# A change to a kernel

A Trainium2 kernel in Tile. Each change is traced through the code before it is run; then its result is given, and at the end why.

## The inputs

From the reference program:

~~~python
D_MODEL = 1024
BATCH = 1
SEQ = 1024
DEPTH = 1
HEAD_DIM = 64
POOL_WIDTH = D_MODEL // 4
POOL_WINDOWS = (2, 4, 8, 16)
POOL_GROUPS = len(POOL_WINDOWS)
POOL_GROUP_DIM = POOL_WIDTH // POOL_GROUPS
ATTN_WIDTH = D_MODEL - POOL_WIDTH
ATTN_HEADS = ATTN_WIDTH // HEAD_DIM
DILATION_CFG = ((128, 1), (512, 4), (2048, 16))
N_DIL = len(DILATION_CFG)
HEADS_PER_DIL = ATTN_HEADS // N_DIL
ATTN_OUT_WIDTH = HEADS_PER_DIL * HEAD_DIM
IN_PROJ_WIDTH = POOL_WIDTH + 3 * ATTN_WIDTH
OUT_PROJ_WIDTH = POOL_WIDTH + ATTN_OUT_WIDTH
ROT_DIM = HEAD_DIM // 4
ROPE_THETA = 500000.0
D_FF = 11 * D_MODEL // 4
CONV_WIDTH = 3
BLOCK = 128
NORM_EPS = 1e-6
N_MOD = 6
kernel_name = "hybrid_pool_dilated_attn_convffn_block"
_drawn_inputs = setup_inputs
def setup_inputs(seed: int = 0) -> dict:
    key = jax.random.key(seed)
    ks = jax.random.split(key, 20)
    f32 = jnp.float32
    nrm = lambda k, shape, s: jax.random.normal(k, shape, f32) * s
    L = DEPTH
    return {
        "x": nrm(ks[0], (BATCH, SEQ, D_MODEL), 1.0),
        "c": nrm(ks[1], (BATCH, D_MODEL), 1.0),
        "positions": jnp.broadcast_to(jnp.arange(SEQ, dtype=jnp.int32), (BATCH, SEQ)),
        "w_ada": nrm(ks[2], (L, D_MODEL, N_MOD * D_MODEL), D_MODEL ** -0.5),
        "b_ada": nrm(ks[3], (L, N_MOD * D_MODEL), 0.02),
        "g_pre_mix": 1.0 + nrm(ks[4], (L, D_MODEL), 0.05),
        "g_post_mix": 1.0 + nrm(ks[5], (L, D_MODEL), 0.05),
        "g_pre_ffn": 1.0 + nrm(ks[6], (L, D_MODEL), 0.05),
        "g_post_ffn": 1.0 + nrm(ks[7], (L, D_MODEL), 0.05),
        "w_in": nrm(ks[8], (L, D_MODEL, IN_PROJ_WIDTH), D_MODEL ** -0.5),
        "w_pool": nrm(ks[9], (L, POOL_GROUPS, POOL_GROUP_DIM, POOL_GROUP_DIM), POOL_GROUP_DIM ** -0.5),
        "b_pool": nrm(ks[10], (L, POOL_GROUPS, POOL_GROUP_DIM), 0.02),
        "pool_scale": 1.0 + nrm(ks[11], (L, POOL_WIDTH), 0.05),
        "w_out": nrm(ks[12], (L, OUT_PROJ_WIDTH, D_MODEL), OUT_PROJ_WIDTH ** -0.5),
        "w_up": nrm(ks[13], (L, D_MODEL, 2 * D_FF), D_MODEL ** -0.5),
        "conv_w": nrm(ks[14], (L, CONV_WIDTH, D_FF), CONV_WIDTH ** -0.5),
        "conv_b": nrm(ks[15], (L, D_FF), 0.02),
        "w_down": nrm(ks[16], (L, D_FF, D_MODEL), D_FF ** -0.5),
    }
def setup_inputs(seed=0):
    import zlib
    import numpy as np
    out = dict(_drawn_inputs(seed))
    spreads = {}
    factors = {'b_pool': 5.37, 'conv_b': 7.711}
    for name, (base, spread) in spreads.items():
        noise = np.random.default_rng([zlib.crc32(name.encode()), seed]).standard_normal(out[name].shape)
        drawn = base * np.exp(spread * noise) if base else spread * noise
        out[name] = __import__('jax').numpy.asarray(drawn.astype(out[name].dtype))
    for name, factor in factors.items():
        out[name] = (out[name] * factor).astype(out[name].dtype)
    return out
~~~

## The kernel

This version passes the check below. Parts that the changes do not touch are left out, as marked.

~~~python
from contextlib import ExitStack
import numpy as np
import concourse.bass as bass
import concourse.tile as tile
from concourse import mybir
from concourse._compat import with_exitstack
F32 = mybir.dt.float32
F32R = mybir.dt.float32r
I32 = mybir.dt.int32
AF = mybir.ActivationFunctionType
ALU = mybir.AluOpType
P = 128
S = 1024
D = 1024
NT = S // P
NK = D // P
DFF = 2816
NC_FF = DFF // P
# ... lines 19 to 25 left out
def _two_pi_parts():
    rest, parts = 2.0 * np.pi, []
    for _ in range(4):
        e = np.floor(np.log2(rest)) - 7
        c = np.floor(rest / 2.0**e) * 2.0**e
        parts.append(float(c))
        rest -= c
    parts.append(float(np.float32(rest)))
    return parts
COLS = {}
def _layout():
    at = 0
    for name, n in (
        ("g_pre_mix", 8), ("g_post_mix", 8), ("g_pre_ffn", 8), ("g_post_ffn", 8), ("b_ada", 48), ("c", 8),
        ("b_pool", 2), ("pool_scale", 2), ("conv_b", NC_FF), ("conv_w0", NC_FF), ("conv_w1", NC_FF),
        ("conv_w2", NC_FF), ("freq", 8),
    ):
        COLS[name] = (at, at + n)
        at += n
    return at
NCOL = _layout()
CONST = {}
def _const_layout():
    at = 0
    for name, n in (("ident", P), ("invw", 2), ("invn", 32), ("band", 2 * P), ("pairs", P)):
        CONST[name] = (at, at + n)
        at += n
    return at
NCONST = _const_layout()
LAST_X = (8, 6)
TURN_AT = ((5, 4, 0, 0), (6, 2, 0, 1), (6, 7, 1, 0), (7, 2, 1, 1), (8, 3, 2, 0), (8, 7, 2, 1), (9, 7, 3, 0), (10, 3, 3, 1))
START = "a0 x0 i0 x1 x2 x3 x4 x5 w0 a1 w1 a2 a3 w2 a4 a5 w3 a6 a7 x6 x7 m0"
WARM = (5, 5, 5)
NB = 2
NRM = 6
RT = 3
SPL = 3
MU = 2
LAG_0 = 8
ON_ACT = ((4, 0), (6, 1))
MSPL = 6
MLAG = (20, 48)
# ... lines 68 to 77 stand in the diff
SLOTS = ((2, 3), (4, 5), (0, 1), (6, 7))
LAG_QK, LAG_T, LAG_PV, LAG_AT, LAG_S, LAG_K, GAP = 9, 7, 4, 11, 16, 4, 4
@with_exitstack
def block_kernel(ctx: ExitStack, tc: tile.TileContext, x, pos, cols, rows, consts, w_ada_a, w_ada_b, w_in_u,
                 w_in_p, w_pool, w_out, w_up, w_down, out):
    nc = tc.nc
    cp = ctx.enter_context(tc.tile_pool(name="cp", bufs=1))
    sp = ctx.enter_context(tc.tile_pool(name="sp", bufs=2))
    rp = ctx.enter_context(tc.tile_pool(name="rp", bufs=2))
    r1 = ctx.enter_context(tc.tile_pool(name="r1", bufs=1))
    mr = [None]
    r2 = ctx.enter_context(tc.tile_pool(name="r2", bufs=1))
    wp = ctx.enter_context(tc.tile_pool(name="wp", bufs=6))
    pp = ctx.enter_context(tc.tile_pool(name="pp", bufs=1, space=bass.MemoryType.PSUM))
    PS = pp.tile([P, 8, 512], F32, name="PS")
    def bank(b, n=None):
        return PS[:, b, :] if n is None else PS[:, b, :n]
    def copy(eng, o, i):
        if eng is nc.scalar:
            nc.scalar.activation(o, i, AF.Copy)
        else:
            eng.tensor_copy(o, i)
    cst = cp.tile([P, NCONST], F32, name="cst")
    col = cp.tile([P, NCOL], F32, name="col")
    posi = cp.tile([P, NT], I32, name="posi")
    nc.sync.dma_start(col, cols)
# ... lines 104 to 122 left out
    def newton(sd, mean, n=1):
# ... lines 124 to 130 left out
        nc.vector.tensor_scalar(v, v, -0.5, 1.5, op0=ALU.mult, op1=ALU.add)
        return r0, v
    def rsqrt_parts(ssq, sd, n=1):
        return newton(sd, lambda v: nc.vector.tensor_scalar(v, ssq, 1.0 / D, EPS, op0=ALU.mult, op1=ALU.add), n)
# ... lines 135 to 137 left out
    def split(raw, wh, wl, hi_eng=None, lo_eng=None):
        copy(hi_eng or nc.scalar, wh, raw)
        (lo_eng or nc.vector).tensor_tensor(wl, raw, wh.bitcast(F32), ALU.subtract)
    def load_raw(src, n):
        raw = rp.tile([P, n], F32, name="raw", tag="raw")
        nc.sync.dma_start(raw, src)
        return raw
    def load_piece(src, n, lo_eng=None):
        raw = load_raw(src, n)
        wh = wp.tile([P, n], F32R, name="wh", tag="wh")
        wl = wp.tile([P, n], F32R, name="wl", tag="wl")
        split(raw, wh, wl, lo_eng=lo_eng)
        return wh, wl
    xv = x.rearrange("(t p) d -> p t d", p=P)
    def wide(name):
        parts = [r2.tile([P, 2, D], F32, name=f"{name}0", tag="r2a"), r2.tile([P, 2, D], F32, name=f"{name}1", tag="r2b"),
                 r2.tile([P, 4, D], F32, name=f"{name}2", tag="r2c")]
        return [parts[0][:, 0], parts[0][:, 1], parts[1][:, 0], parts[1][:, 1]] + [parts[2][:, i] for i in range(4)]
# ... lines 156 to 169 left out
    hh = r1.tile([P, NK, S], F32R, name="hh", tag="ra")
    hl_ = [r1.tile([P, n, S], F32R, name="hl", tag=t) for n, t in ((4, "rb0"), (2, "rb1"), (2, "rb2"))]
    hl = [hl_[0][:, k] for k in range(4)] + [hl_[i][:, k] for i in (1, 2) for k in range(2)]
    def unit_piece(u, j, lo_eng=None):
        return load_piece(w_in_u[u, :, 2 * j:2 * j + 2, :], 768, lo_eng)
    def load_unit(u):
        return [unit_piece(u, j) for j in range(4)]
    def proj_mm(o, t, ws, k):
        wh, wl = ws[k // 2]
        c0 = (k % 2) * 384
        a, b = hh[:, k, t * P:(t + 1) * P], hl[k][:, t * P:(t + 1) * P]
        nc.tensor.matmul(o, a, wh[:, c0:c0 + 384], start=k == 0, stop=False)
        nc.tensor.matmul(o, a, wl[:, c0:c0 + 384], start=False, stop=False)
        nc.tensor.matmul(o, b, wh[:, c0:c0 + 384], start=False, stop=k == 7)
# ... lines 184 to 190 left out
    def angles():
# ... lines 192 to 194 left out
        nc.vector.tensor_scalar(turns, ang, INV_2PI, MAGIC, op0=ALU.mult, op1=ALU.add)
        nc.vector.tensor_scalar(turns, turns, MAGIC, None, op0=ALU.subtract)
        for part in _two_pi_parts():
            nc.vector.scalar_tensor_tensor(ang, turns, -part, ang, op0=ALU.mult, op1=ALU.add)
# ... lines 199 to 202 left out
        nc.vector.tensor_scalar(cos, cos, -2.0, 1.0, op0=ALU.mult, op1=ALU.add)
# ... lines 204 to 214 left out
    def evac(un, t, b):
        m, j = divmod(t, 2)
        if m not in un.qs:
            un.qs[m] = bq.tile([P, 2, 256], F32, name="qs", tag="qs", bufs=2)
        nc.scalar.activation(un.qs[m][:, j], PS[:, b, 0:256], AF.Copy)
        if un.g == 0:
            nc.vector.tensor_copy(un.V[:, t], PS[:, b, 256:384])
            return
        vs = bq.tile([P, P], F32, name="vs", tag="vs", bufs=3)
        nc.vector.tensor_copy(vs, PS[:, b, 256:384])
        if un.g == 1:
            dst = vscr[1].rearrange("(r n i) c -> n i r c", r=4, n=2)[t // 4, 32 * (t % 4):32 * (t % 4) + 32]
        else:
            dst = vscr[2].rearrange("(r i) c -> i r c", r=16)[8 * t:8 * t + 8]
        nc.sync.dma_start(dst, vs)
    def rope(un, m):
        q4 = un.qs[m].rearrange("p t (a d) -> p t a d", d=HD)
        t1, t2 = q4[:, :, :, 0:8], q4[:, :, :, 8:16]
# ... lines 233 to 235 left out
        nc.vector.tensor_mul(tm[:, 0], t1, cb)
        nc.vector.tensor_mul(tm[:, 1], t2, sb)
        nc.vector.tensor_mul(tm[:, 2], t2, cb)
        nc.vector.tensor_mul(tm[:, 3], t1, sb)
        nc.vector.tensor_sub(t1, tm[:, 0], tm[:, 1])
        nc.vector.tensor_add(t2, tm[:, 2], tm[:, 3])
    un = Unit(0, None)
    with tc.tile_pool(name="st", bufs=2) as st:
        wa, raws = [], []
        def load(what, i):
# ... lines 246 to 251 left out
            elif what == "w":
                raws.append(load_raw(w_in_u[0, :, 2 * i:2 * i + 2, :], 768))
            else:
                w = st.tile([P, 8, 256], F32, name="wa", tag="wa", bufs=3)
                nc.sync.dma_start(w, w_ada_a[i])
                wa.append(w)
# ... lines 258 to 272 left out
        def mods(kc, part):
# ... lines 274 to 280 left out
            for j in ((1,), (2, 3))[part]:
                for i in range(2):
                    kb = 4 * i + j
                    nc.vector.scalar_tensor_tensor(accs[kc][:, i], w[:, kb], cact[:, kb:kb + 1], accs[kc][:, i],
                                                   op0=ALU.mult, op1=ALU.add)
# ... lines 286 to 291 left out
        def columns(kc):
            nc.vector.tensor_scalar(acol[:, kc:kc + 1], PS[:, 7, 257:258], bsc1[:, kc:kc + 1], cl("g_pre_mix", kc),
                                    op0=ALU.add, op1=ALU.mult)
# ... lines 295 to 299 left out
        def warm(n):
            for _ in range(n):
                nc.tensor.matmul(bank(5, P), ones, ones, start=True, stop=True)
# ... lines 303 to 308 left out
        def h_rest(g):
# ... lines 310 to 314 left out
            copy(nc.scalar, hh[:, 4 * g:4 * g + 4, NS * P:], h32)
            return h32
        def l_rest(g, h32):
            for i, o, n in ((0, hl_[0], 4),) if g == 0 else ((0, hl_[1], 2), (2, hl_[2], 2)):
                k = 4 * g + i
                nc.vector.tensor_tensor(o[:, :, NS * P:], h32[:, i:i + n], hh[:, k:k + n, NS * P:].bitcast(F32),
                                        ALU.subtract)
        def piece(j):
            wh = wp.tile([P, 768], F32R, name="wh", tag="wh")
            wl = wp.tile([P, 768], F32R, name="wl", tag="wl")
            split(raws[j], wh, wl)
            ws.append((wh, wl))
        def proj(kc, part, ts_=range(NS)):
            wh, wl = ws[kc // 2]
            cc = slice((kc % 2) * 384, (kc % 2) * 384 + 384)
            for t in ts_:
                if part:
                    nc.tensor.matmul(bank(t, 384), hl[kc][:, t * P:(t + 1) * P], wh[:, cc], start=False, stop=kc == 7)
                else:
                    a = hh[:, kc, t * P:(t + 1) * P]
                    nc.tensor.matmul(bank(t, 384), a, wh[:, cc], start=kc == 0, stop=False)
                    nc.tensor.matmul(bank(t, 384), a, wl[:, cc], start=False, stop=False)
        def h_chunk(kc):
# ... lines 338 to 340 left out
            copy(nc.scalar, hh[:, kc, 0:NS * P], h32)
            return h32
        def low(kc, h32):
            nc.vector.tensor_tensor(hl[kc][:, 0:NS * P], h32, hh[:, kc, 0:NS * P].bitcast(F32), ALU.subtract)
        with tc.manual_schedule(engines={ET.PE, ET.Activation, ET.DVE, ET.Pool}):
            order = START.split()
# ... lines 347 to 352 left out
            loads(order.index("a3"))
# ... lines 354 to 369 left out
            low(0, h32)
            for kc in range(1, NK):
# ... lines 372 to 388 left out
                low(kc, h32)
# ... lines 390 to 397 left out
            for t in range(NS):
# ... lines 399 to 402 left out
                if t < 2:
                    evac(un, t, t)
# ... lines 405 to 410 left out
    def mod_acc(s, hf):
        acc = cp.tile([P, 512], F32, name="macc", tag="macc")
        for kb in range(8):
# ... lines 414 to 417 left out
            else:
                nc.vector.scalar_tensor_tensor(acc, raw, cact2[:, kb:kb + 1], acc, op0=ALU.mult, op1=ALU.add)
        return acc
    def mod_row(s, brow, grow, o, mb, hf, later):
        acc = mod_acc(s, hf)
        sl = slice(hf * 512, (hf + 1) * 512)
        parts = []
        def parted():
            for name in ("mah", "mal"):
                parts.append(mr[0].tile([P, 512], F32R, name=name, tag="mraw", bufs=2))
            split(acc, *parts)
        def fin():
            for i in range(2):
                nc.tensor.matmul(bank(mb), onesr, parts.pop(0), start=i == 0, stop=i == 1)
            for r, op in ((brow, ALU.add), (grow, ALU.mult)):
                rw = mr[0].tile([P, 512], F32, name="mraw", tag="mraw", bufs=2)
                nc.sync.dma_start(rw, rows[r:r + 1, sl].to_broadcast([P, 512]))
                nc.vector.tensor_tensor(o[:, sl], bank(mb) if op == ALU.add else o[:, sl], rw, op)
        later(parted, True)
        later(fin)
    def mod_col(s, mb, hf, use, later):
        acc = mod_acc(s, hf)
        m = bank(mb)
        def fin():
# ... lines 442 to 444 left out
        later(fin)
# ... lines 446 to 451 left out
    class Queue:
        def __init__(self):
            self.slot, self.tasks, self.n, self.flush = 0, [], 0, False
        def at(self, due, fn, ok=None):
            self.n += 1
            self.tasks.append((due, self.n, fn, ok))
        def after(self, lag, fn, ok=None):
            self.at(self.slot + lag, fn, ok)
        def run(self, everything=False):
            self.flush = everything
            while True:
                due = [x for x in sorted(self.tasks, key=lambda x: x[:2])
                       if (everything or x[0] <= self.slot) and (x[3] is None or x[3]())]
                if not due:
                    return
                self.tasks.remove(due[0])
                due[0][2]()
# ... lines 469 to 471 left out
    Q = Queue()
# ... lines 473 to 476 left out
    def y_part(t, hf, i):
        pb, c = y_bank(t), ORDER[i]
        wh, wl = wo[c]
        sl = slice(hf * 512, (hf + 1) * 512)
        a, b = cat[c][0][:, t * P:(t + 1) * P], cat[c][1][:, t * P:(t + 1) * P]
        nc.tensor.matmul(bank(pb + hf), a, wh[:, sl], start=i == 0, stop=False)
        nc.tensor.matmul(bank(pb + hf), a, wl[:, sl], start=False, stop=False)
        nc.tensor.matmul(bank(pb + hf), b, wh[:, sl], start=False, stop=i == 3)
    with tc.tile_pool(name="bp", bufs=1) as bp, tc.manual_schedule(engines={ET.PE}):
# ... lines 486 to 493 left out
        def turn_qk(un, m):
# ... lines 495 to 503 left out
            for a, dst in ((0, un.qT), (1, un.kT)):
# ... lines 505 to 514 left out
                copy(nc.scalar if a else nc.vector, o, i)
# ... lines 516 to 518 left out
            un.ready = Q.slot + LAG_K
        def project(un, prev):
            def mm(t, lo=0, hi=NK):
                for k in range(lo, hi):
                    proj_mm(bank(t % 2, 384), t, un.ws, k)
# ... lines 524 to 526 left out
            if un.ui == 0:
                turned(0)
                for m in (1, 2):
                    mm(m + 5, 0, 4)
                    for t in range(2 * m, 2 * m + 2):
                        evac(un, t, t)
                    rope(un, m)
                    turned(m)
            for m in range(0 if un.ui else 3, 4):
                for t in range(2 * m, 2 * m + 2):
                    mm(t, 0 if un.ui else 4)
                    evac(un, t, t % 2)
                rope(un, m)
                turned(m)
        def attend(un, start, gap=GAP, blocks=range(NT)):
            for i, b in enumerate(blocks):
                need = 4 if un.g else b // 2 + 1
                Q.at(start + gap * i, lambda b=b: score(un, b),
                     lambda b=b, need=need: un.scored >= b and (Q.slot >= un.free or Q.flush) and (
                         un.turned > need or un.turned == need and (Q.slot >= un.ready or Q.flush)))
        def score(un, b):
# ... lines 548 to 558 left out
            for h in range(2):
                nc.vector.tensor_tensor_reduce(out=pm[:, h, 0:nk * P], in0=PS[:, 2 + h, 0:nk * P], in1=mask,
                                               op0=ALU.add, op1=ALU.max, scale=1.0, scalar=-3e38,
# ... lines 562 to 570 left out
        def turn_p(un, b, pm, U, nk, k0):
# ... lines 572 to 577 left out
            copy(nc.scalar if b % 2 else nc.vector, pt[:, 0:2 * nk * P], bank(tbk, 2 * nk * P))
            Q.after(LAG_PV, lambda: weigh(un, b, pt, U, nk, k0))
        def weigh(un, b, pt, U, nk, k0):
# ... lines 581 to 586 left out
            copy(nc.vector if b % 2 else nc.scalar, U[:, :, 0:HD], bank(6, P).rearrange("p (h d) -> p h d", h=2))
# ... lines 588 to 595 left out
        def merge(pr, b, U):
            us = [U]
            for g in (1, 2):
                R = bp.tile([P, 2, UW], F32, name="R", tag=f"R{g}", bufs=2)
                nc.sync.dma_start(R.rearrange("p h c -> p (h c)"), uscr[g][b * P:(b + 1) * P])
                us.append(R)
# ... lines 602 to 615 left out
            at = bp.tile([P, 2, HD], F32, name="at", tag="at", bufs=2)
            for h in range(2):
                nc.vector.tensor_scalar_mul(at[:, h], us[1][:, h, 0:HD], sm[:, 1, h:h + 1])
                for g in (2, 0):
                    nc.vector.scalar_tensor_tensor(at[:, h], us[g][:, h, 0:HD], sm[:, g, h:h + 1], at[:, h],
                                                   op0=ALU.mult, op1=ALU.add)
            Q.after(LAG_AT, lambda: turn_a(pr, b, at))
        def turn_a(pr, b, at):
            tbk = tbank()
            nc.tensor.transpose(bank(tbk, P), at.rearrange("p h d -> p (h d)"), ident)
            ch, cw = cat[2 + pr]
            sl = slice(b * P, (b + 1) * P)
            nc.scalar.activation(ch[:, sl], bank(tbk, P), AF.Copy)
            nc.vector.tensor_tensor(cw[:, sl], bank(tbk, P), ch[:, sl].bitcast(F32), ALU.subtract)
# ... lines 630 to 637 left out
        def pool(c, w, u, lag):
            wh, wl = w
            nc.vector.memset(u[:, 0:PAD], 0.0)
            for hf in range(2):
                o = bank(hf)
                for k in range(NK):
                    a, b = hh[:, k, hf * 512:(hf + 1) * 512], hl[k][:, hf * 512:(hf + 1) * 512]
                    ks = slice(k * P, (k + 1) * P)
                    nc.tensor.matmul(o, wh[:, ks], a, start=k == 0, stop=False)
                    nc.tensor.matmul(o, wh[:, ks], b, start=False, stop=False)
                    nc.tensor.matmul(o, wl[:, ks], a, start=False, stop=k == 7)
# ... lines 649 to 654 left out
            src, dst = u, sa
            steps = 2 if c == 0 else 4
            for s in range(steps):
                prt = slice(64 if s == steps - 1 else 0, P)
                sh = 1 << s
                if s == steps - 1:
                    nc.scalar.activation(dst[0:64, PAD:], src[0:64, PAD:], AF.Copy)
                nc.vector.tensor_add(dst[prt, PAD:], src[prt, PAD:], src[prt, PAD - sh:PAD + S - sh])
                src, dst = dst, (sb if dst is sa else sa)
            iw = cs("invw")[:, c:c + 1]
            invn = cst[:, CONST["invn"][0] + 16 * c:CONST["invn"][0] + 16 * c + 16]
            nc.vector.scalar_tensor_tensor(dst[:, PAD + 16:], src[:, PAD + 16:], iw, u[:, PAD + 16:], op0=ALU.mult,
                                           op1=ALU.subtract)
            nc.vector.tensor_mul(dst[:, PAD:PAD + 16], src[:, PAD:PAD + 16], invn)
# ... lines 669 to 673 left out
        def pool_mix(c, u, mix, hf):
            sl = slice(PAD + hf * 512, PAD + (hf + 1) * 512)
            nc.tensor.matmul(bank(7), wpd[:, c], mix[:, sl], start=True, stop=True)
            nc.scalar.activation(u[:, sl], bank(7), AF.Identity, bias=bps[:, c:c + 1], scale=cl("pool_scale", c))
            split(u[:, sl], *[x[:, hf * 512:(hf + 1) * 512] for x in cat[c]])
        prev = None
        for ui in range(5):
# ... lines 681 to 691 left out
            if MU <= ui <= MU + 2:
                for hf in range(2):
                    due = Q.slot + MLAG[hf]
                    later = lambda f, ahead=False, due=due: Q.at(due - MSPL * ahead, f)
# ... lines 696 to 708 left out
        wps.append(load_piece(w_in_p[0], 1024))
# ... lines 710 to 723 left out
    a1 = r1.tile([P, 2, 2, 4, S // 2], F32R, name="a1", tag="ra")
    raw_a = r1.tile([P, 2, 4, S // 2], F32, name="raw_a", tag="rb0")
    a22, a11 = raw_a[:, 0], raw_a[:, 1]
    a21, a12 = (r1.tile(half, F32, name="raw_b", tag=f"rb{i}") for i in (1, 2))
# ... lines 728 to 733 left out
    if True:
        ep = mid.enter_context(tc.tile_pool(name="ep", bufs=1))
        st8 = [{} for _ in range(NT)]
        def y_mm(t, lo, hi):
            for n in range(lo, hi):
# ... lines 739 to 771 left out
                    nc.tensor.transpose(PS[:, 6 + c // 512, c % 512:c % 512 + P], st8[2 * m + j]["xr"][:, k * P:(k + 1) * P],
                                        ident)
        def h_split(m, r):
            cols = slice((m % 2) * 256, (m % 2) * 256 + 256)
            dst = (a11, a12, a21, a22)[2 * (m // 2) + r][:, :, cols]
            for i in range(4):
                k = 4 * r + i
                nc.scalar.activation(dst[:, i], PS[:, 6 + i // 2, (i % 2) * 256:(i % 2) * 256 + 256], AF.Identity,
                                     bias=bcol2[:, k:k + 1], scale=acol2[:, k:k + 1])
            if m < 2:
                _, h, l = A["11" if r == 0 else "12"][0]
                split(dst, h[:, :, cols], l[:, :, cols])
        lo_t, hi_t, all_t = slice(0, 256), slice(256, 512), slice(0, 512)
        SRC = {"22": a22, "s2": a11, "s3": a21, "s4": a12}
        def parts(name, cols, of=(0, 1), lo_eng=None):
            for k, h, l in A[name][of[0]:of[-1] + 1]:
                split(SRC[name][:, k:k + h.shape[1], cols], h[:, :, cols], l[:, :, cols], lo_eng=lo_eng)
        def side(name, k):
            for k0, h, l in reversed(A[name]):
                if k >= k0:
                    return h[:, k - k0], l[:, k - k0]
        def pairs_of(name):
            tiles = [[wp.tile([P, 2, 512], F32R, name=name + x, tag="w" + x) for x in "hl"] for _ in range(2)]
            A[name] = [(2 * i, *t) for i, t in enumerate(tiles)]
# ... lines 796 to 805 stand in the diff
        TURNS = {(t, n): (m, r) for t, n, m, r in TURN_AT}
        up_load(0)
        up_load(1)
        with tc.manual_schedule(engines={ET.PE, ET.Activation, ET.DVE, ET.Pool}):
            def slot(key):
                if key in TURNS:
                    x_turn(*TURNS[key])
                    h_split(*TURNS[key])
            def step(t):
                y_stats(t)
                if t:
                    x_stats(t - 1)
                y_norm(t)
                if t:
                    x_norm(t - 1)
            root(cat[0][0][:, S - 1:S].bitcast(F32), scale=0.0)
            for t in range(3):
                y_mm(t, 6, 8)
                step(t)
            for t in range(3, NT):
                for n in range(8):
                    slot((t, n))
                    y_mm(t, n, n + 1)
                step(t)
            for c in range(AHEAD + 1):
                if c + 2 <= AHEAD:
                    up_load(c + 2)
                if c == 2:
                    raws = [rp.tile([P, 2, 512], F32, name="raws", tag="raw") for _ in range(2)]
                    raws = [t[:, i] for t in raws for i in range(2)]
                    for i in range(4):
# ... lines 837 to 844 stand in the diff
                    if (8 + c, n) == TURN_AT[-2][:2]:
                        sums(lo_t, range(4))
                        parts("s1", lo_t)
                        parts("s2", lo_t)
                    if (8 + c, n) == LAST_X:
                        x_stats(NT - 1)
                        x_norm(NT - 1)
                        s1 = r2.tile([P, 2] + half[1:], F32R, name="s1", tag="r2c")
                        A["s1"] = [(0, s1[:, 0], s1[:, 1])]
                        SRC["s1"] = r2.tile(half, F32, name="s1t", tag="r2a")
                        pairs_of("s2")
                    wh, wl = (x[:, n * P:(n + 1) * P] for x in wu[c])
                    ah, al = side("11" if n < 4 else "12", n % 4)
                    o = bank(SLOTS[c][n // 4])
                    nc.tensor.matmul(o, wh, ah, start=n % 4 == 0, stop=False)
                    nc.tensor.matmul(o, wh, al, start=False, stop=False)
                    nc.tensor.matmul(o, wl, ah, start=False, stop=n % 4 == 3)
            mid.close()
            fp = ctx.enter_context(tc.tile_pool(name="fp", bufs=1))
            p1 = fp.tile([P, 2, 512], F32R, name="p1")
            raw4 = [fp.tile(half, F32, name=f"rw{i}") for i in range(2)]
            VV = [fp.tile([P, S], F32, name=f"VV{i}") for i in range(3)]
            GG = fp.tile([P, 2, S], F32, name="GG")
            cv = fp.tile([P, S], F32, name="cv")
            q2 = fp.tile([P, 8, 8], F32, name="q2")
            UU = cp.tile([P, 2, 512], F32, name="UU", tag="gtg")
            def load4(c):
                if c < NC_FF:
                    nc.sync.dma_start(raw4[c % 2], w_up[c])
            load4(1)
            load4(2)
            ring = [(t[:, i], t[:, i + 1]) for t, i in ((p0, 0), (p0, 2), (p1, 0))]
            at = {"p": 0, "r": 0}
            W, TR = {}, {("t4", 0): b21}
            def start_piece(n, src):
                W[n, 0] = new_piece()
                split(src, *W[n, 0])
# ... lines 882 to 890 stand in the diff
                at[key] = 0
# ... lines 892 to 903 stand in the diff
                    nc.tensor.matmul(o, wh[:, ks], ah, start=k == 0, stop=False)
                    nc.tensor.matmul(o, wh[:, ks], al, start=False, stop=False)
# ... lines 906 to 947 stand in the diff
            start_piece("t3", b12)
# ... lines 949 to 958 stand in the diff
            gm = r1.tile(half, F32, name="gm", tag="rb1")
            pool_r = [b11, b12, b22, gm[:, 2], gm[:, 3], b21]
    gscr = tc.dram_tile([NC_FF // 2, 7, P, 512], F32, name="gscr")
    gtf_d = tc.dram_tile([1, D], F32, name="gtf_d")
    with tc.manual_schedule(engines={ET.PE, ET.Activation, ET.DVE, ET.Pool}):
# ... lines 964 to 974 stand in the diff
        def prep(n, c):
            b11, b21, b12, b22 = (raw4[c % 2][:, i] for i in range(4))
            if n == 5:
                if c > 1:
                    total("t4", c - 1, t2r, raw4[(c - 1) % 2][:, 1])
                    load4(c + 1)
                total("t1", c, b11, b12)
                key, src = "t1", TR["t1", c]
            elif n == 6:
# ... lines 984 to 991 stand in the diff
                total("t3", c, b12, b22)
                key, src = "t3", TR["t3", c]
            else:
# ... lines 995 to 1002 stand in the diff
            nc.vector.scalar_tensor_tensor(cv[:, 2:], g[:, :S - 2], cl("conv_w0", c), cv[:, 2:], op0=ALU.mult,
                                       op1=ALU.add)
            nc.scalar.activation(cv, cv, AF.Gelu_apprx_tanh)
        def gated(c, v):
            nc.vector.scalar_tensor_tensor(v, cv, -1.0, v, op0=ALU.mult, op1=ALU.mult)
            keep(c, c % 2, v[:, lo])
            if c % 2:
                keep(c, 2, v[:, hi])
        def keep(c, i, g):
            nc.sync.dma_start(gscr[c // 2, i], g)
        def act_sum(c, i):
            g0, g1 = VV[(c - 1) % 3], VV[c % 3]
            o, a, b, op = ((s1g, g1[:, hi], g0[:, hi], ALU.subtract), (g0[:, hi], g0[:, lo], g0[:, hi], ALU.subtract),
# ... lines 1016 to 1023 stand in the diff
                one = [done]
            ahead = [(n, k) for n in (2, 1) for k in one]
            old = [(4, c - 1)] * (c > 0)
            if c in SKIP or not ahead:
# ... lines 1028 to 1034 stand in the diff
            nc.sync.dma_start(raw, w_ada_b[3, hf, kb])
            if kb == 0:
                nc.vector.tensor_scalar_mul(acc, raw, cact2[:, 0:1])
            else:
                nc.vector.scalar_tensor_tensor(acc, raw, cact2[:, kb:kb + 1], acc, op0=ALU.mult, op1=ALU.add)
# ... lines 1040 to 1064 stand in the diff
        DW, R1, R2 = {}, [], []
        def load_down(dst, k, i, j):
            nc.sync.dma_start(dst, w_down[2 * k + i, :, j * 512:(j + 1) * 512])
        def prep_down(i):
            if i >= len(dq):
                return
            n, k = dq[i]
            act = fetch(gscr[k, {1: 0, 2: 1, 3: 6, 4: 2, 5: 3, 6: 4, 7: 5}[n]])
            w = new_piece()
            if n == 5:
                raw = R1[k]
            elif n == 6:
                raw = R2[k]
                load_down(raw, k, 1, 1)
                nc.gpsimd.tensor_tensor(raw, raw, R1[k], ALU.add)
            else:
                r = raw = new_raw()
                load_down(r, k, *{1: (0, 0), 2: (1, 0), 3: (1, 1), 4: (1, 0), 7: (1, 1)}[n])
                if n in (1, 7):
                    load_down(R1[k], k, 0, 1)
                    nc.gpsimd.tensor_tensor(R1[k], R1[k], r, ALU.add)
                    raw = r if n == 1 else R1[k]
                elif n == 4:
# ... lines 1088 to 1107 stand in the diff
                    R = r1.tile([P, 16, 512], F32, name="R1", tag="ra")
                    R1 += [R[:, j] for j in range(KD)]
# ... lines 1110 to 1131 stand in the diff
        extend(ring, "p", [(t[:, 2 * i], t[:, 2 * i + 1]) for t in more for i in range(2)])
        gtf = VV[1]
        nc.sync.dma_start(gtf, gtf_d.to_broadcast([P, D]))
        O = {}
        for n in ("u", "11", "12", "22"):
            ts_ = [wp.tile([P, 2, 512], F32, name="o" + n, tag=t) for t in ("wh", "wl")]
            O[n] = [ts_[i // 2][:, i % 2] for i in range(4)]
# ... lines 1139 to 1145 stand in the diff
            for k in ks:
                (gh, gl), (wh, wl) = DW[n, k]
                nc.tensor.matmul(o, gh[:, ts_], wh, start=k == 0, stop=False)
                nc.tensor.matmul(o, gh[:, ts_], wl, start=False, stop=False)
                nc.tensor.matmul(o, gl[:, ts_], wh, start=False, stop=k == KD - 1)
        def y_half(T, hf, y):
            sl = slice(hf * 512, (hf + 1) * 512)
            nc.scalar.activation(cv[:, sl], y, AF.Square, accum_out=q2[:, T, hf:hf + 1])
            nc.vector.tensor_mul(y, y, gtf[:, sl])
        def y_end(T, ys, order):
            q = q2[:, T]
            xr = raw4[1][:, 2 * (T % 2):2 * (T % 2) + 2].rearrange("p a b -> p (a b)")
            nc.sync.dma_start(xr, x1v[:, T])
            a, b = order
            nc.vector.tensor_scalar(q[:, 2:3], q[:, b:b + 1], 1.0 / D, EPS, op0=ALU.mult, op1=ALU.add)
            sd = sp.tile([P, 1], F32, name="sd", tag="sm_sd")
            nc.scalar.activation(sd, q[:, a:a + 1], AF.Sqrt, bias=q[:, 2:3], scale=1.0 / D)
            r0, v = newton(sd, lambda v: nc.vector.tensor_scalar(v, q[:, a:a + 1], 1.0 / D, q[:, 2:3], op0=ALU.mult,
                                                                 op1=ALU.add))
            nc.vector.tensor_scalar_mul(q[:, 3:4], v, r0)
            for hf in order:
                sl = slice(hf * 512, (hf + 1) * 512)
                nc.vector.scalar_tensor_tensor(ys[hf], ys[hf], q[:, 3:4], xr[:, sl], op0=ALU.mult, op1=ALU.add)
                nc.sync.dma_start(out[T * P:(T + 1) * P, sl], ys[hf])
        def out_sum(n, t):
            o, u, y11, y12, y22 = dbank(n, t), O["u"][t], O["11"][t], O["12"][t], O["22"][t]
            if n == 1:
                copy(nc.scalar, u, o)
# ... lines 1174 to 1192 left out
        for i, (n, k) in enumerate(dq):
            while ready < i + AHEAD_D:
                prep_down(ready)
                ready += 1
            if n == DOWN[-1] and k > KD - ENDS:
                continue
            ks = range(k, KD) if n == DOWN[-1] and k == KD - ENDS else (k,)
# ... lines 1200 to 1203 left out
def _host(inputs):
# ... lines 1205 to 1208 left out
    cols = np.concatenate(
# ... lines 1210 to 1234 left out
    w_up = f["w_up"][0].reshape(2, 4, P, 2, NC_FF, P).transpose(4, 2, 3, 0, 1, 5).reshape(NC_FF, P, 4, 512)
    return {
        "x": f["x"][0], "pos": f["positions"][0].reshape(NT, P).T, "cols": cols, "rows": rows, "consts": consts,
        "w_ada_a": w_ada_a, "w_ada_b": w_ada_b, "w_in_u": w_in_u, "w_in_p": w_in_p,
        "w_pool": f["w_pool"][0].reshape(2, P, 64), "w_out": f["w_out"][0].reshape(4, P, 1024), "w_up": w_up,
        "w_down": f["w_down"][0].reshape(NC_FF, P, 1024),
    }
def kernel(**inputs):
# ... lines 1243 to 1246 left out
    for name, a in _host(inputs).items():
        a = np.ascontiguousarray(a)
        arrays[f"in_{name}_dram"] = a
        args.append(nc.dram_tensor(f"in_{name}_dram", a.shape, mybir.dt.from_np(a.dtype), kind="ExternalInput").ap())
    args.append(nc.dram_tensor("out_0_dram", (1, S, D), F32, kind="ExternalOutput").ap()[0])
# ... lines 1252 to 1255 left out
~~~

## The check

Each version is built for the chip and then run in the instruction-level simulator with its race detector on. The run must end, and the outputs must be finite and agree with the reference within bounds. A version can fail by a data race, a semaphore race, a deadlock, NaN or inf, wrong values, a read of memory that it has not written, or a refusal by the build. The simulator fills memory that was never written with NaN and refuses most reads of bytes that still belong to an earlier tile. Tile gives a tile its slot at its first write; tiles of one tag take their slots in the order in which the code first writes them, while other ready work may be reordered; a deadlock over slots is found when the kernel is built. The race detector takes semaphore waits and drains, with what follows from them, as order. Queue order serves between TensorE's matmuls and transposes, except in the row-tile case below; on another engine it does not order a compute instruction's write after an earlier compute instruction's read, whatever the distance. It also counts as data races, when nothing orders them, two engines on one PSUM bank and 32-partition quadrant, reads included; two matmuls from different row tiles of one tiling mode into one bank and quadrant; and two Pool instructions in which different Q7 cores both read or both write the same 16 partitions, the cores being counted from each operand's start partition. A wait on an engine's compute instruction covers its earlier compute instructions. Most reads of SBUF or PSUM bytes last written under another tensor's name are refused, padding included.

## Change 1, to the kernel above

~~~diff
--- before.py
+++ after.py
@@ -68,10 +68,9 @@
 SPACE = 3
 AHEAD = 3
 GATE_AT = 16
-SKIP = (0, 7, 14)
-LAST_4 = 0
+SKIP = (0, 1, 4)
 ENDS = 6
-S_LAG = 3
+LAG_LO, LAG_EV = 1, 1
 AHEAD_D = 6
 LEAD = 6
 RAWS = 4
@@ -796,10 +795,9 @@
         def sums(cols, which):
             m11, m12, m21, m22, m1 = (x[:, :, cols] for x in (a11, a12, a21, a22, SRC["s1"]))
             for i in which:
-                eng, o, a, b, op = ((nc.vector, m1, m22, m21, ALU.subtract), (nc.vector, m11, m1, m11, ALU.add),
-                                    (nc.vector, m12, m11, m12, ALU.subtract),
-                                    (nc.vector if cols == lo_t else nc.gpsimd, m21, m11, m22, ALU.subtract))[i]
-                eng.tensor_tensor(o, a, b, op)
+                o, a, b, op = ((m1, m22, m21, ALU.subtract), (m11, m1, m11, ALU.add), (m12, m11, m12, ALU.subtract),
+                               (m21, m11, m22, ALU.subtract))[i]
+                nc.vector.tensor_tensor(o, a, b, op)
         wu = {}
         def up_load(c):
             wu[c] = load_piece(w_up[c, :, 0:2], 1024)
@@ -837,8 +835,6 @@
                         nc.sync.dma_start(raws[i], w_up[0, :, i])
                     b11, b21, b12, b22 = raws
                     t2r = cp.tile([P, 512], F32, name="t2r", tag="macc")
-                    for o, a, b in ((b11, b11, b12), (t2r, b11, b22), (b12, b12, b22), (b21, b21, t2r)):
-                        nc.gpsimd.tensor_tensor(o, a, b, ALU.add)
                     p0 = r2.tile([P, 4, 512], F32R, name="p0", tag="r2b")
                 for n in range(8):
                     slot((8 + c, n))
@@ -882,9 +878,8 @@
             def first(c):
                 if c >= NC_FF:
                     return
-                a, b = (bank(x) for x in SLOTS[c % 4])
-                copy(nc.scalar, UU[:, c % 2], a)
-                nc.vector.tensor_add(GG[:, c % 2, 0:512], UU[:, c % 2], b)
+                copy(nc.scalar, UU[:, c % 2], done_with(1, c))
+                nc.vector.tensor_add(GG[:, c % 2, 0:512], UU[:, c % 2], done_with(2, c))
             def extend(of, key, new):
                 k = at[key] % len(of)
                 of[:] = new + of[k:] + of[:k]
@@ -892,12 +887,18 @@
             def new_piece():
                 at["p"] += 1
                 return ring[(at["p"] - 1) % len(ring)]
-            USES = {1: ("11", 1, 0), 2: ("12", 2, 1), 3: ("s4", 3, 1), 4: ("22", "t4", 0), 5: ("s1", "t1", 1),
-                    6: ("s2", "t2", 0), 7: ("s3", "t3", 0)}
+            USES = {1: ("11", 1), 2: ("12", 2), 3: ("s4", 3), 4: ("22", "t4"), 5: ("s1", "t1"), 6: ("s2", "t2"),
+                    7: ("s3", "t3")}
+            used = {(n, c): SLOTS[c][n - 1] for c in range(AHEAD + 1) for n in (1, 2)}
+            idle = []
+            def done_with(n, c):
+                idle.append(used[n, c])
+                return bank(used.pop((n, c)))
             def product(n, c):
-                a, w, b = USES[n]
+                a, w = USES[n]
                 wh, wl = W.pop((w, c))
-                o = bank(LAST_4 if (n, c) == (4, NC_FF - 1) else SLOTS[c % 4][b])
+                used[n, c] = idle.pop(0)
+                o = bank(used[n, c])
                 for k in range(4):
                     ks = slice(k * P, (k + 1) * P)
                     ah, al = side(a, k)
@@ -906,42 +907,41 @@
                     nc.tensor.matmul(o, wl[:, ks], ah, start=False, stop=k == 3)
             lo, hi = slice(0, 512), slice(512, 1024)
             def evac(n, c):
-                a, b = (bank(x) for x in SLOTS[c % 4])
                 u, v = UU[:, c % 2], VV[c % 3]
                 if n == 6:
-                    nc.vector.tensor_sub(u, u, a)
-                    nc.vector.tensor_add(v[:, hi], u, b)
+                    nc.vector.tensor_sub(u, u, done_with(6, c))
+                    nc.vector.tensor_add(v[:, hi], u, done_with(5, c))
                 elif n == 3:
-                    nc.vector.tensor_add(v[:, lo], v[:, hi], b)
+                    nc.vector.tensor_add(v[:, lo], v[:, hi], done_with(3, c))
                 elif n == 7:
-                    nc.vector.tensor_add(u, u, a)
-                    nc.vector.tensor_add(v[:, hi], v[:, hi], a)
+                    o = done_with(7, c)
+                    nc.vector.tensor_add(u, u, o)
+                    nc.vector.tensor_add(v[:, hi], v[:, hi], o)
                 elif n == 4:
-                    if c == NC_FF - 1:
-                        a = bank(LAST_4)
                     g = GG[:, c % 2]
-                    nc.vector.tensor_add(g[:, hi], u, a)
+                    nc.vector.tensor_add(g[:, hi], u, done_with(4, c))
                     nc.scalar.activation(cv, g, AF.Identity, bias=cl("conv_b", c), scale=cl("conv_w2", c))
-                    LATER.append((0, lambda: taps(c, g)))
-                    LATER.append((1, lambda: gated(c, v)))
-            v, u = VV[0], UU[:, 0]
-            a, b = (bank(x) for x in SLOTS[0])
+            def start_sum(n, o, a, b):
+                TR[n, 0] = o
+                nc.vector.tensor_tensor(o, a, b, ALU.add)
             sums(hi_t, (0, 1))
+            start_sum("t1", b11, b11, b12)
             start_piece("t1", b11)
             parts("s1", hi_t)
             first(0)
-            sums(hi_t, (2, 3))
+            product(5, 0)
+            sums(hi_t, (2,))
             parts("s2", hi_t)
+            start_sum("t2", t2r, b11, b22)
             start_piece("t2", t2r)
-            product(5, 0)
+            product(6, 0)
+            first(1)
             start_piece(3, b22)
-            product(6, 0)
-            nc.vector.tensor_add(v[:, hi], u, b)
             pairs_of("s4")
             parts("s4", all_t)
-            nc.vector.tensor_sub(u, u, a)
-            nc.vector.tensor_sub(v[:, hi], v[:, hi], a)
             product(3, 0)
+            sums(hi_t, (3,))
+            start_sum("t3", b12, b12, b22)
             more = r1.tile(half, F32R, name="more", tag="rb2")
             ring[:] = [(more[:, 2 * i], more[:, 2 * i + 1]) for i in range(2)]
             at["p"] = 0
@@ -949,10 +949,10 @@
             pairs_of("s3")
             parts("s3", all_t)
             product(7, 0)
+            evac(6, 0)
+            start_sum("t4", b21, b21, t2r)
             evac(3, 0)
-            first(1)
             A["22"] = [(0, *(r2.tile(half, F32R, name="b22", tag=t) for t in ("r2a", "r2b")))]
-            parts("22", all_t, lo_eng=nc.gpsimd)
             more = r1.tile([P, 8, 512], F32R, name="more", tag="rb0")
             ring += [(more[:, 2 * i], more[:, 2 * i + 1]) for i in range(4)] + [(p1[:, 0], p1[:, 1])]
             s1g = cp.tile([P, 512], F32, name="s1g", tag="cst")
@@ -964,11 +964,15 @@
         def new_raw():
             at["r"] += 1
             return pool_r[(at["r"] - 1) % len(pool_r)]
-        def fetch(src):
+        def fetch(src, low=True):
             r, w = new_raw(), new_piece()
             nc.sync.dma_start(r, src)
-            split(r, *w)
-            return w
+            copy(nc.scalar, w[0], r)
+            if low:
+                lower(r, *w)
+            return w if low else (w, r)
+        def lower(r, wh, wl):
+            nc.vector.tensor_tensor(wl, r, wh.bitcast(F32), ALU.subtract)
         def total(n, c, a, b):
             t = TR[n, c] = t2r if n == "t2" else new_raw()
             nc.gpsimd.tensor_tensor(t, a, b, ALU.add)
@@ -984,8 +988,9 @@
                 total("t2", c, TR["t1", c], b22)
                 key, src = "t2", t2r
             elif n in (1, 2):
-                W[n, c] = fetch(w_up[c, :, n - 1])
-                return
+                w, r = fetch(w_up[c, :, n - 1], False)
+                W[n, c] = w
+                return lambda: lower(r, *w)
             elif n == 3:
                 key, src = 3, b22
             elif n == 7:
@@ -995,8 +1000,9 @@
                 if c == NC_FF - 1:
                     total("t4", c, t2r, b21)
                 key, src = "t4", TR["t4", c]
-            W[key, c] = new_piece()
-            split(src, *W[key, c])
+            w = W[key, c] = new_piece()
+            copy(nc.scalar, w[0], src)
+            return lambda: lower(src, *w)
         def taps(c, g):
             nc.vector.scalar_tensor_tensor(cv[:, 1:], g[:, :S - 1], cl("conv_w1", c), cv[:, 1:], op0=ALU.mult,
                                        op1=ALU.add)
@@ -1016,8 +1022,9 @@
                            (g0[:, lo], s1g, g0[:, lo], ALU.add), (g1[:, lo], g0[:, lo], g1[:, lo], ALU.subtract))[i]
             nc.vector.tensor_tensor(o, a, b, op)
             keep(c, (3, 5, 4, 6)[i], o)
-        steps, done, FIRST = [], AHEAD, {}
+        steps, done, START_AT = [], AHEAD, {}
         for c in range(NC_FF):
+            START_AT[c] = len(steps)
             one = []
             if c not in SKIP and done < NC_FF - 1:
                 done += 1
@@ -1028,7 +1035,6 @@
                 steps += [(5, c), (6, c)] + old + [(3, c), (7, c)]
             else:
                 steps += [(5, c)] + old + [(6, c)] + ahead + [(3, c), (7, c)]
-            FIRST[len(steps) - 3 + (len(ahead) == 0)] = c + 1
         steps.append((4, NC_FF - 1))
         def gate_acc(hf, kb):
             raw, acc = gm[:, 0], gm[:, 1]
@@ -1040,25 +1046,42 @@
             if kb == 7:
                 nc.sync.dma_start(raw[0:1], rows[5:6, hf * 512:(hf + 1) * 512])
         def gate_sum(hf, c):
-            o = bank(SLOTS[(c + 2) % 4][1])
+            used["gate", c] = idle.pop(0)
+            o = bank(used["gate", c])
             nc.tensor.matmul(o, ones, gm[:, 1], start=True, stop=True)
             row, g, sl = gm[0:1, 0], gm[0:1, 1], slice(hf * 512, (hf + 1) * 512)
             nc.sync.dma_start(g, rows[7:8, sl])
-            nc.vector.tensor_tensor(row, o[0:1], row, ALU.add)
+            def add():
+                nc.vector.tensor_tensor(row, done_with("gate", c)[0:1], row, ALU.add)
             def fin():
                 nc.vector.scalar_tensor_tensor(row, row, -1.0 if hf else 1.0, g, op0=ALU.mult, op1=ALU.mult)
                 nc.sync.dma_start(gtf_d[:, sl], row)
-            LATER.append((2, fin))
-        EXTRA, LATER = {}, []
+            at_step(now[0] + 1, add)
+            at_step(now[0] + 3, fin)
+        tasks, now, EXTRA = [], [4], {}
+        def at_step(i, f):
+            tasks.append((i, len(tasks), f))
+            tasks.sort(key=lambda t: t[:2])
+        def run_tasks(upto, n=10**6):
+            while n and tasks and tasks[0][0] <= upto:
+                tasks.pop(0)[2]()
+                n -= 1
+        def finish_4(c):
+            i, g, v = now[0], GG[:, c % 2], VV[c % 3]
+            at_step(i + 1, lambda: taps(c, g))
+            at_step(i + 2, lambda: gated(c, v))
+            for k in range(4 * (c % 2)):
+                at_step(i + 3 + k, lambda k=k: act_sum(c, k))
+        def later_evac(n, c):
+            if n in (3, 4, 6, 7):
+                at_step(now[0] + LAG_EV, lambda: (evac(n, c), finish_4(c) if n == 4 else None))
         for hf, c in ((0, GATE_AT), (1, GATE_AT + 3)):
             i = steps.index((5, c))
             EXTRA.setdefault(i, []).append(lambda hf=hf, c=c: gate_sum(hf, c))
             for kb in range(8):
                 EXTRA.setdefault(i - 14 + kb, []).append(lambda hf=hf, kb=kb: gate_acc(hf, kb))
-        for j in range(NC_FF // 2):
-            i4 = steps.index((4, 2 * j + 1))
-            for i in range(4):
-                EXTRA.setdefault(i4 + S_LAG + i, []).append(lambda j=j, i=i: act_sum(2 * j + 1, i))
+        for c in range(1, NC_FF - 1):
+            EXTRA.setdefault(START_AT[c] + 5, []).append(lambda c=c: at_step(now[0], lambda: first(c + 1)))
         DOWN = (1, 2, 6, 5, 3, 7, 4)
         KD = NC_FF // 2
         dq = [(n, k) for n in DOWN for k in range(KD)]
@@ -1088,20 +1111,25 @@
                     nc.gpsimd.tensor_tensor(r, r, R2[k], ALU.add)
             split(raw, *w)
             DW[n, k] = act, w
-        ready = [4]
-        def prep_up(to):
+        ready, lows = [4], []
+        def prep_up(to, low):
             while ready[0] < min(to, len(steps)):
-                prep(*steps[ready[0]])
+                lows.append(prep(*steps[ready[0]]))
                 ready[0] += 1
-        prep_up(5)
+            while lows and ready[0] - len(lows) < min(low, len(steps)):
+                lows.pop(0)()
+        prep_up(6, 5)
+        parts("22", all_t)
+        prep_up(6, 6)
         evac(7, 0)
-        prep_up(6)
         for i, (n, c) in enumerate(steps):
             if i < 4:
                 continue
+            now[0] = i
             for f in EXTRA.get(i, ()):
                 f()
-            prep_up(i + 1 + min(LEAD, i - 2))
+            to = i + 1 + min(LEAD, i - 2)
+            prep_up(to, to - LAG_LO)
             left = len(steps) - i
             if left <= 5:
                 if not R1:
@@ -1110,22 +1138,17 @@
                     extend(pool_r, "r", [raw4[0][:, j] for j in range(4)] + [R[:, j] for j in range(KD, 16)])
                 for j in {5: (0, 1), 4: (2,), 3: (3,), 1: (4,)}.get(left, ()):
                     prep_down(j)
-            due = [f for d, f in LATER if d == 0]
-            LATER[:] = [(d - 1, f) for d, f in LATER if d]
-            for f in due:
-                f()
+            run_tasks(i)
+            while not idle:
+                run_tasks(10**6, 1)
             product(n, c)
-            evac(n, c)
-            first(FIRST.get(i, NC_FF))
+            later_evac(n, c)
             if (n, c) == (5, NC_FF - 1):
                 more = r2.tile([P, 8, 512], F32R, name="tail", tag="r2c")
                 extend(ring, "p", [(more[:, 2 * j], more[:, 2 * j + 1]) for j in range(4)])
-        for d, f in LATER:
-            f()
-        for i in sorted(EXTRA):
-            if i >= len(steps):
-                for f in EXTRA[i]:
-                    f()
+        while tasks:
+            now[0] = tasks[0][0]
+            run_tasks(now[0])
     with tc.manual_schedule(engines={ET.PE}):
         ready = 5
         more = [r2.tile([P, 4, 512], F32R, name="tail", tag=t) for t in ("r2a", "r2b")]
@@ -1139,7 +1162,7 @@
         more = [wp.tile([P, 2, 512], F32, name="R2", tag=t) for t in ("wh", "wl") for _ in range(2)]
         R2 += [t[:, i] for t in more for i in range(2)] + [GG[:, i // 2, (i % 2) * 512:(i % 2) * 512 + 512] for i in range(3)]
         def dbank(n, t):
-            return bank(((6, 7, 2, 3), (0, 1, 4, 5))[DOWN.index(n) % 2][t])
+            return bank(idle[4 * (DOWN.index(n) % 2) + t])
         def down(n, t, ks):
             o = dbank(n, t)
             ts_ = slice(t * P, (t + 1) * P)
~~~

### Trace

1. The diff, in its order.
 - Constants: `SKIP` becomes (0, 1, 4); `LAST_4` and `S_LAG` go; `LAG_LO`, `LAG_EV` are 1.
 - `sums` always runs on `nc.vector`.
 - The four early Pool sums on `b11`, `t2r`, `b12`, `b21` go.
 - `first`, `product`, `evac` take PSUM banks from `used` and `idle` in place of `SLOTS`.
 - Prologue of the up projection: `start_sum` on DVE, products and evacuations reordered, `parts("22", all_t, ...)` removed from before the tile `more` with tag "rb0".
 - `fetch`, `prep`: the low half is deferred as a returned `lower`.
 - `FIRST` becomes `START_AT`; `LATER` becomes `tasks` with `at_step` and `run_tasks`.
 - `prep_up(to, low)`; `parts("22", all_t)` now stands between `prep_up(6, 5)` and `prep_up(6, 6)`.
 - Tail: `while tasks`; `dbank` indexes `idle`.

2. Prologue sums. `b11 = b11 + b12` comes first, then `t2r = b11 + b22`, then `b12 = b12 + b22`, then `b21 = b21 + t2r`. These are the removed loop's four operations in its order. `start_piece(3, b22)` reads an unmodified `b22`. `sums(hi_t, (2,))` precedes `parts("s4")`, and `(3,)` precedes `parts("s3")`. Values agree.

3. Banks in the prologue. `used` starts as (1,0):2, (2,0):3, (1,1):4, (2,1):5, (1,2):0, (2,2):1, (1,3):6, (2,3):7. `first(0)` gives idle [2,3]; product 5 takes 2, product 6 takes 3; `first(1)` gives [4,5]; product 3 takes 4, product 7 takes 5. `evac(6, 0)` then frees 3 and 2, and `evac(3, 0)` frees 4. No `pop(0)` meets an empty list, and no bank is taken before the code has issued its evacuation.

4. Does `while not idle: run_tasks(10**6, 1)` spin for ever? Steps 0-3 are (5,0),(6,0),(3,0),(7,0); 4-8 are (5,1),(6,1),(4,0),(3,1),(7,1); 9-15 are (5,2),(4,1),(6,2),(2,4),(1,4),(3,2),(7,2). Before step 4 idle holds 4 banks. After products: 3, 2, then 3 after step 6 (evac 6 returned 2), 3, 3. At step 9 evac(7,1) and `first(2)` return 3 and product 5 takes one, leaving 5. Step 14 gets `first(3)` back. At c = 4 only (1,5),(2,5) are held ahead; `first(5)` comes at 28. A gate bank costs one for one step. For c = 20, `first(21)` falls on `START_AT[20] + 5`, right after (1,21). The list stays non-empty.

5. Tie order: `(i, len(tasks), f)` is not monotone once tasks are popped. Could a swap at one step break a value? `first(c + 1)` at START+5 rewrites `UU` and `GG` of parity c-1; evac(4,c-1) is at START+2 and `taps` at START+3, both earlier. For c = 3 the act sums run at 29..32, while evac(6,5) at 31 writes only the high half of `VV[2]`, last used by act sum 1 at 30; evac(3,5) is at 34. No same-step pair conflicts.

6. Deferred `lower`. At i = 4, `to` is 7 and `low` is 6, so lows for steps 4 and 5 have been issued. In the steady state, product i has its low half issued several steps earlier. `b22` of c-1 is lowered while step (7,c-1) is prepared, before `load4` refills it at `prep(5, c)`. This holds.

7. The moved `parts("22", all_t)`. Its source is `SRC["22"] = a22`, and `a22 = raw_a[:, 0]` with `raw_a = r1.tile([P, 2, 4, S // 2], F32, name="raw_a", tag="rb0")`. Pool `r1` has `bufs=1`. The new tile is `more = r1.tile([P, 8, 512], F32R, name="more", tag="rb0")`, the same single slot. Is `more` first written before `parts("22")`?

8. Ring by hand. After `at["p"] = 0` the ring is two pieces of the "rb2" tile. `start_piece("t3", b12)` takes index 0 and leaves `at["p"]` at 1. Then `ring += [...four pieces of rb0...] + [(p1[:, 0], p1[:, 1])]`, so the ring has 7 entries: 0-1 rb2, 2-5 rb0, 6 p1. The lines between there and the second manual block (`s1g`, `gm`, `pool_r`, `gscr`, `gtf_d`) take no piece.

9. `prep_up(6, 5)` starts with `ready[0]` at 4. `prep(5, 1)` calls `new_piece`, which returns index 1 (rb2). `prep(6, 1)` calls it again: `at["p"]` is 3 and `ring[2]` is the first rb0 piece. Next comes `copy(nc.scalar, w[0], src)`, a ScalarE write into `more` of "rb0". Only the low half of step 5 is held back; `low` does not limit the copies. After `prep_up` returns comes `parts("22", all_t)`, whose `split` begins with a ScalarE copy reading `a22`.

10. Can the order be satisfied? `more` gets its slot at its first write, which needs `raw_a` released. The release depends on all accessors of `raw_a`, including the `parts("22")` copy and its subtraction. Both the step-5 copy and the `parts("22")` copy are Activation instructions in `tc.manual_schedule(engines={ET.PE, ET.Activation, ET.DVE, ET.Pool})`, so they keep code order, and the Trainium skill states that ScalarE's queue is strict FIFO. The copy into rb0 waits for a copy behind it in its own stream. In the old code `parts("22")` stood ahead of the tile `more`, so this wait did not arise.

11. Is there an escape, such as a second slot or another home for `a22`? `r1` has one buffer per tag, and `A["22"]` in "r2a"/"r2b" holds only the results. `prep_up(6, 6)` is too late, since it only lowers. The cycle stands on every schedule.

12. Remaining places: the final `while tasks` loop empties the queue and all eight banks return to `idle`, so `dbank` finds eight distinct entries. The moved `nc.vector` sums are legal SBUF operations.

13. Weighing: values, banks, task order and deferred lows hold. The single slot "rb0" is asked for by the step-5 ScalarE copy while `raw_a` still has a later ScalarE reader. This cycle should be met while the kernel is built, before any run, so the forecast is a slot deadlock.

Verdict before the run: it deadlocks (chance of passing: 4 in 100).

### Result

The version deadlocked.

~~~text
DeadlockException: Deadlock detected!
Tile R1_7375 (needed by I-7380, InstDMACopy from kernel.py::1090) is waiting for a slot of tag 'ra' of pool 'r1' (bufs=1); all of that tag's slots are held by a1_4141.
Tile more_4883 (needed by I-4894, InstActivation from kernel.py::96) is waiting for a slot of tag 'rb0' of pool 'r1' (bufs=1); all of that tag's slots are held by raw_a_4142.
If the tiles on a line above must be live at the same time, raise bufs= for their tag or give some of them another tag.
  line 1275, in kernel: with tile.TileContext(nc) as tc:
~~~

## Trying a fix

Steps 9 and 10 found this. I-4894 is the ScalarE copy into `more_4883`; `raw_a_4142` holds the one "rb0" slot. The "ra" line for `R1_7375` and `a1_4141` likely follows from the blocked stream. Only step 5's copy must move behind `parts("22", all_t)`.

~~~diff
--- before.py
+++ after.py
@@ -1119,5 +1119,5 @@
             while lows and ready[0] - len(lows) < min(low, len(steps)):
                 lows.pop(0)()
-        prep_up(6, 5)
+        prep_up(5, 5)
         parts("22", all_t)
         prep_up(6, 6)
~~~

`prep_up(5, 5)` prepares only `(5, 1)`, whose piece is index 1 in "rb2", and issues its low half. `parts("22", all_t)` then finishes with `raw_a`; `prep_up(6, 6)` takes ring index 2 in "rb0" afterwards. Both preparations stay complete before step 4. No tile or space is added. The remaining risk is a race or wrong value in the new task order that the build failure hid, or an independent "ra" wait. Chance of passing: 88 in 100.

The patched version passed the check.

The run confirms the cause: with step 5 prepared after `parts("22", all_t)`, the build and the check pass, although the patched version was not run on a chip. Both lines of the message are gone, but the "ra" line was never tested apart. The patch cures the fault. It gives up one piece of the change's order, the preparation of step 5 ahead of the `a22` split, and keeps the rest.

## Why change 1 failed

The deciding rule is one slot per tag, given at the first write: it comes from `bufs=1` and the check's own text. `tc.manual_schedule` keeps the Activation order, so the last ScalarE reads of `a22` have to stand in the code before the first write of `more`, which is a ScalarE copy. Before the change `parts("22", all_t, lo_eng=nc.gpsimd)` stood ahead of the tile `more` and of both preparations, which protected these lines.

On a chip. The build stops while the instructions are being ordered, so no program exists and nothing reaches a chip.

The trace in hindsight. The forecast was right, and steps 7 to 10 decided it.

Step 5 is false in one place: "evac(4,c-1) is at START+2 and `taps` at START+3" fails for c = 1 and c = 4, which are in `SKIP`. There (4, c-1) is the third step, so the evacuation is at START+3 and `taps` at START+4. Both still precede `first(c + 1)` at START+5, so its conclusion stands.

The bank counts of steps 3 and 4 recount correctly. The patched version keeps the bank lists, deferred lows and task queue, and it passes, which settles those doubts for the check.

To carry over. When a change moves the last readers of a tile past a preparation call, count the ring index to see whether that call makes the first write of another tile in the same one-slot tag. If both sit on one engine under a manual schedule with the write first, the build deadlocks. A chain of waits through other engines that leads from the write to one of those readers closes the same cycle.
